# A change to a kernel

A Trainium2 kernel in Tile. Each change is traced through the code before it is run; then its result is given, and at the end why.

## The inputs

From the reference program:

~~~python
D_MODEL = 1024
BATCH = 1
SEQ = 1024
DEPTH = 2
GDN_HEADS = 4
GDN_DK = 128
GDN_DV = 128
GDN_CHUNK = 64
CONV_K = 4
MLA_HEADS = 8
MLA_Q_LORA = 384
MLA_KV_LORA = 256
MLA_NOPE = 128
MLA_ROPE = 64
MLA_DV = 128
ROPE_THETA = 10000.0
Q_BLOCK = 128
LRU_WIDTH = 512
LRU_BLOCKS = 8
LRU_BW = LRU_WIDTH // LRU_BLOCKS
RG_C = 8.0
RMS_EPS = 1e-6
L2_EPS = 1e-6
GDN_WIDTH = GDN_HEADS * GDN_DV
MLA_WIDTH = MLA_HEADS * MLA_DV
MIX_WIDTH = GDN_WIDTH + MLA_WIDTH + LRU_WIDTH
MLA_QK = MLA_NOPE + MLA_ROPE
IN_SPLITS = (GDN_HEADS * GDN_DK, GDN_HEADS * GDN_DK, GDN_WIDTH, GDN_HEADS, GDN_HEADS, GDN_WIDTH,
             MLA_Q_LORA, MLA_KV_LORA, MLA_ROPE, MLA_WIDTH,
             LRU_WIDTH, LRU_WIDTH)
IN_WIDTH = sum(IN_SPLITS)
kernel_name = "hybrid_gdn_mla_rglru_parallel_heads"
~~~

The reference program's inputs, by name, type and shape:

~~~text
x: float32 [1, 1024, 1024]
norm_gain: float32 [2, 1024]
w_in: float32 [2, 1024, 4808]
gdn_conv_w: float32 [2, 4, 1536]
gdn_a_log: float32 [2, 4]
gdn_dt_bias: float32 [2, 4]
gdn_out_norm: float32 [2, 128]
mla_q_norm: float32 [2, 384]
mla_w_uq: float32 [2, 384, 1536]
mla_kv_norm: float32 [2, 256]
mla_w_ukv: float32 [2, 256, 2048]
lru_conv_w: float32 [2, 4, 512]
lru_conv_b: float32 [2, 512]
lru_w_r: float32 [2, 8, 64, 64]
lru_b_r: float32 [2, 512]
lru_w_i: float32 [2, 8, 64, 64]
lru_b_i: float32 [2, 512]
lru_a_param: float32 [2, 512]
w_out: float32 [2, 2048, 1024]
final_norm: float32 [1024]
~~~

## The kernel

This version passes the check below. Parts that the changes do not touch are left out, as marked.

~~~python
import itertools
from contextlib import contextmanager
import numpy as np
import concourse.bass as bass
import concourse.tile as tile
from concourse import mybir
F32 = mybir.dt.float32
F32R = mybir.dt.float32r
AF = mybir.ActivationFunctionType
ALU = mybir.AluOpType
AX = mybir.AxisListType
T = 1024
DM = 1024
L = 2
H2 = 512
EPS = 1e-6
BIG = 1.0e30
C_NG = 0
C_GCONV = 8
C_LCONV = C_GCONV + 48
C_LCB = C_LCONV + 16
C_LBR = C_LCB + 4
C_LBI = C_LBR + 4
C_LAP = C_LBI + 4
C_QN = C_LAP + 4
C_KVN = C_QN + 3
C_ON = C_KVN + 2
C_ALOG = C_ON + 1
C_DTB = C_ALOG + 4
C_FN = C_DTB + 4
NPAR = C_FN + 8
K_ID = 0
K_U = 128
K_H0 = 256
K_H1 = 384
K_MA = 512
K_MT = 640
K_MZ = 768
K_CAUS = 896
K_ONE = 1024
NCON = 1152
MT_MISC = 0
MT_Q = 1
MT_K = 5
MT_V = 9
MT_GZ = 13
MT_MZ = 17
MT_LX = 25
MT_LZ = 29
MT_MQ = 33
MT_MKV = 36
NMT = 38
class Trunk:
    LOW = 20000
    PROJ = 0
    def __init__(self, tc, i, o):
        self.tc, self.nc, self.i, self.o = tc, tc.nc, i, o
    @contextmanager
    def prio(self, d):
        self.tc.cur_priority += d
        yield
        self.tc.cur_priority -= d
    def big(self):
        return self.pb.tile([128, T], F32, name="pbig", tag="pbig")
    def bank(self, tag):
        return self.ps.tile([128, H2], F32, name="ps" + tag, tag=tag)
    def act(self, out, in_, func, **kw):
        self.nc.scalar.activation(out, in_, func, **kw)
    def stt(self, out, in0, s, in1, op0, op1):
        self.nc.vector.scalar_tensor_tensor(out, in0, s, in1, op0, op1)
    def tt(self, out, a, b, op):
        self.nc.vector.tensor_tensor(out, a, b, op)
    def gts(self, out, a, s):
        self.nc.gpsimd.tensor_scalar(out, a, s, 1.0, ALU.mult, ALU.mult)
    def load_w(self, src, nk, cols):
        nc = self.nc
        n = nk * cols
        st = self.pw.tile([128, self.wn], F32, name="wst", tag="wst")
        nc.sync.dma_start(st[:, :n], src.rearrange("p k c -> p (k c)"))
        hi = self.pw.tile([128, self.wn], F32R, name="whi", tag="whi")
        lo = self.pw.tile([128, self.wn], F32R, name="wlo", tag="wlo")
# ... lines 82 to 89 left out
    def mm3(self, out, pairs):
        nc = self.nc
        n = len(pairs)
        for j, (ah, al, bh, bl) in enumerate(pairs):
            nc.tensor.matmul(out, ah, bh, start=(j == 0), stop=False)
            nc.tensor.matmul(out, ah, bl, start=False, stop=False)
            nc.tensor.matmul(out, al, bh, start=False, stop=(j == n - 1))
    def split(self, hi, lo, x, eng=None):
        self.nc.scalar.copy(hi, x)
        (eng or self.nc.vector).tensor_tensor(lo, x, hi.bitcast(F32), ALU.subtract)
    def in_tile(self, l, m):
        hi, lo = self.load_w(self.i["w_in"][l, m], 8, 128)
        p = self.big()
        with self.prio(self.LOW):
            for n in range(2):
                s = slice(n * H2, (n + 1) * H2)
                self.mm3(p[:, s], [(hi[:, k], lo[:, k], self.hh[k][:, s], self.hl[k][:, s]) for k in range(8)])
        return p
    def conv(self, y, p, w, bias=None):
        if bias is None:
            self.act(y, p, AF.Copy, scale=w[:, 3:4])
        else:
            self.act(y, p, AF.Identity, scale=w[:, 3:4], bias=bias)
        for d in (1, 2, 3):
            self.stt(y[:, d:], p[:, : T - d], w[:, 3 - d : 4 - d], y[:, d:], ALU.mult, ALU.add)
    def silu2(self, out, z):
        self.act(out, z, AF.Tanh, scale=0.5)
        self.stt(out, out, 1.0, z, ALU.add, ALU.mult)
    def c4(self, name):
        return self.pa.tile([128, T], F32, name=name, tag="c4", bufs=4)
    def newton(self, r, x):
        self.tt(x, x, r, ALU.mult)
        self.tt(x, x, r, ALU.mult)
        self.nc.vector.tensor_scalar(x, x, -0.5, 1.5, ALU.mult, ALU.add)
        self.tt(r, r, x, ALU.mult)
    def add_squares(self, alloc, acc, x, eng):
        sq = alloc("sq")
        self.act(sq, x, AF.Square)
        if acc is None:
            return sq
        eng.tensor_tensor(acc, acc, sq, ALU.add)
        return acc
# ... lines 132 to 145 left out
    def norm_half(self, alloc, xs, acc, n, gain, tag):
        r = self.rms_bcast(alloc, acc, H2, DM, tag)
        s = slice(n * H2, (n + 1) * H2)
        for k in range(8):
            h = alloc("hf")
            self.stt(h, xs[k], gain[:, k : k + 1], r, ALU.mult, ALU.mult)
            self.split(self.hh[k][:, s], self.hl[k][:, s], h)
    def new_h(self):
        self.hh = [self.ph.tile([128, T], F32R, name="h", tag="h") for _ in range(8)]
        self.hl = [self.ph.tile([128, T], F32R, name="h", tag="h") for _ in range(8)]
    def gates(self, l):
        nc, pa, par = self.nc, self.pg, self.par
# ... lines 158 to 161 left out
        gt = pa.tile([128, 8, 64], F32, name="gt")
# ... lines 163 to 167 left out
        beta = pa.tile([128, 8, 4], F32, name="beta")
        self.act(beta, gt[:, :, 0:4], AF.Tanh, scale=0.5)
        nc.vector.tensor_scalar(beta, beta, 0.5, 0.5, ALU.mult, ALU.add)
        x1 = pa.tile([128, 8, 4], F32, name="x1")
        self.tt(x1, gt[:, :, 32:36], b3(par[:, C_DTB : C_DTB + 4]), ALU.add)
        na = pa.tile([128, 4], F32, name="na")
        self.act(na, par[:, C_ALOG : C_ALOG + 4], AF.Exp)
        sp = pa.tile([128, 8, 4], F32, name="sp")
        self.softplus(sp, x1, "gsp", [128, 8, 4])
        g = pa.tile([128, 8, 4], F32, name="g")
        self.stt(g, sp, -1.0, b3(na), ALU.mult, ALU.mult)
        gf = g.rearrange("p a b -> p (a b)")
        pc = self.bank("pr")
        con = self.con
        for j, c in enumerate((K_U, K_H0, K_H1)):
            nc.tensor.matmul(pc[:, 32 * j : 32 * j + 32], con[:, c : c + 128], gf, start=True, stop=True)
        gs = pa.tile([128, 96], F32, name="gs")
        nc.vector.tensor_copy(gs, pc[:, :96])
        gc = gs[:, 0:32]
        ge = pa.tile([128, 96], F32, name="ge")
        self.act(ge, gs, AF.Exp)
        dec = pa.tile([128, 32], F32, name="dec")
        for c in range(2):
            q = slice(64 * c, 64 * c + 64)
            self.tt(dec[q], gs[q, 32 + 32 * c : 64 + 32 * c], gc[q], ALU.subtract)
        self.act(dec, dec, AF.Exp)
        self.g, self.gc, self.eg, self.egl, self.dec, self.beta = gf, gc, ge[:, 0:32], ge[:, 32:96], dec, beta
    def softplus(self, out, x, tag, shape):
        t = self.pg.tile(shape, F32, name="spt", tag=tag)
        self.act(t, x, AF.Abs)
        self.act(t, t, AF.Exp, scale=-1.0)
        self.act(t, t, AF.Ln, bias=1.0)
        self.stt(out, x, 0.0, t, ALU.max, ALU.add)
    def gdn_qkv(self, l, pr, kind, hd, P):
        nc, pa, par = self.nc, self.pa, self.par
        h = 2 * pr + hd
        p = self.in_tile(l, (MT_Q, MT_K, MT_V)[kind] + h)
        y = pa.tile([128, T], F32, name="kT", tag="kT", bufs=2) if kind == 1 else self.c4("y")
        c0 = C_GCONV + (kind * 4 + h) * 4
        with self.prio(-self.LOW):
# ... lines 208 to 210 left out
            if kind:
                self.stt(y, t, 1.0, y, ALU.add, ALU.mult)
                P["kT" if kind == 1 else "vT"].append(y)
                return
            wq = pa.tile([128, 8, 256], F32, name="wq", tag="wq", bufs=2)
            dst = wq[:, :, 64:192]
            t8 = t.rearrange("p (a b) -> p a b", a=8)
            self.stt(dst, t8, 1.0, y.rearrange("p (a b) -> p a b", a=8), ALU.add, ALU.mult)
            self.act(t8, dst, AF.Square)
        pq = self.bank("pr")
        for u in range(8):
            nc.tensor.matmul(pq[:, u : u + 1], t[:, u * 128 : (u + 1) * 128],
# ... lines 223 to 225 left out
    def gdn_new(self):
        return {"kT": [], "vT": [], "wq": [], "ktok": [], "vtok": [], "attn": [], "u": {}, "kd": {},
                "sq": self.pa.tile([128, 8, 2], F32, name="sqk", tag="sqk", bufs=2)}
    def combos(self, q):
        return [(c, 2 * q + c // 2, c % 2, slice(c * 128, c * 128 + 128)) for c in range(4)]
    def gdn_tok(self, pr, P):
        nc, pa = self.nc, self.pa
        sk = pa.tile([128, 16], F32, name="sk", tag="sk", bufs=2)
        for q in range(4):
            for src, dst in (("kT", "ktok"), ("vT", "vtok")):
                pk = self.bank("pr")
                for c, u, hd, cs in self.combos(q):
                    nc.tensor.transpose(pk[:, cs], P[src][hd][:, u * 128 : u * 128 + 128], self.ident)
                kt = pa.tile([128, H2], F32, name=dst, tag="kv2", bufs=8)
                nc.scalar.copy(kt, pk)
                P[dst].append(kt)
                if src == "kT":
                    j = pa.tile([128, 128], F32, name="junk", tag="junk", bufs=1)
                    for c, u, hd, cs in self.combos(q):
                        self.act(j, kt[:, cs], AF.Square, accum_out=sk[:, q * 4 + c : q * 4 + c + 1])
        sm = lambda n: pa.tile([128, 16], F32, name=n, tag=n, bufs=2)
        rk, br, nbr2, br2e, rq, rq2 = sm("rk"), sm("br"), sm("nbr2"), sm("br2e"), sm("rq"), sm("rq2")
        self.act(rk, sk, AF.Ln, bias=self.eps4)
        self.act(rk, rk, AF.Exp, scale=-0.5)
        col = lambda ap: ap.rearrange("p (t h) -> p t h", h=4)[:, :, 2 * pr : 2 * pr + 2]
        r3 = lambda ap: ap.rearrange("p (t h) -> p t h", h=2)
        self.tt(r3(br), r3(rk), self.beta[:, :, 2 * pr : 2 * pr + 2], ALU.mult)
        self.stt(nbr2, br, -1.0, rk, ALU.mult, ALU.mult)
        self.stt(r3(br2e), r3(nbr2), -1.0, col(self.eg), ALU.mult, ALU.mult)
        nc.vector.tensor_scalar(br, br, 0.5, None, ALU.mult)
        self.act(rq, P["sq"].rearrange("p t h -> p (t h)"), AF.Ln, bias=self.eps4)
        self.act(rq, rq, AF.Exp, scale=-0.5)
        nc.vector.tensor_scalar(rq, rq, 128.0 ** -0.5, None, ALU.mult)
        self.tt(rq2, rq, rq, ALU.mult)
        P["br"], P["br2e"], P["nbr2"], P["rq"], P["rq2"] = br, br2e, nbr2, rq, rq2
    def gdn_pre(self, pr, P, q):
        nc, pa, con = self.nc, self.pa, self.con
        ea = pa.tile([128, H2], F32, name="ea", tag="w1", bufs=1)
        et = pa.tile([128, H2], F32, name="et", tag="w2", bufs=1)
        pg = self.bank("pr")
        for c, u, hd, cs in self.combos(q):
            gj = u * 4 + 2 * pr + hd
            nc.tensor.matmul(pg[:, cs], self.g[:, gj : gj + 1].to_broadcast([128, 128]),
                             con[:, K_U : K_U + 128], start=True, stop=True)
        for c, u, hd, cs in self.combos(q):
            gj = u * 4 + 2 * pr + hd
            self.stt(ea[:, cs], pg[:, cs], self.gc[:, gj : gj + 1], con[:, K_MA : K_MA + 128], ALU.subtract, ALU.add)
        self.act(ea, ea, AF.Exp, scale=-1.0)
        for c, u, hd, cs in self.combos(q):
            gj = u * 4 + 2 * pr + hd
            self.stt(et[:, cs], pg[:, cs], self.gc[:, gj : gj + 1], con[:, K_MT : K_MT + 128], ALU.subtract, ALU.add)
        self.act(et, et, AF.Exp)
        pk = self.bank("pr")
        for c, u, hd, cs in self.combos(q):
            k = P["kT"][hd][:, u * 128 : u * 128 + 128]
            nc.tensor.matmul(pk[:, cs], k, k, start=True, stop=True)
        a = pa.tile([128, H2], F32, name="a", tag="am", bufs=2)
        for c, u, hd, cs in self.combos(q):
            self.stt(a[:, cs], pk[:, cs], P["nbr2"][:, q * 4 + c : q * 4 + c + 1], ea[:, cs], ALU.mult, ALU.mult)
        nc.sync.dma_start(self.dn[pr][:, q * H2 : (q + 1) * H2], a)
        pq = self.bank("pr")
        for c, u, hd, cs in self.combos(q):
            nc.tensor.matmul(pq[:, cs], P["kT"][hd][:, u * 128 : u * 128 + 128], P["wq"][hd][:, u, 64:192], start=True, stop=True)
        at = pa.tile([128, H2], F32, name="at", tag="attn", bufs=4)
        self.tt(at, pq, et, ALU.mult)
        P["attn"].append(at)
    def blocks(self, dram, b):
        return bass.AP(dram.tensor, dram.offset + b * (32 * 2048 + 32), [[128, 16], [2048, 32], [1, 32]])
    def gdn_inverse(self, pr):
        nc, pa = self.nc, self.pa
        nn = pa.tile([128, 32, 32], F32, name="inv", tag="inv", bufs=1)
        tmp = pa.tile([64, 256], F32, name="itmp", tag="itmp", bufs=1)
        n, nt = nn[0:64], nn[64:128]
        for b in range(4):
            nc.sync.dma_start(n[16 * b : 16 * b + 16], self.blocks(self.dn[pr], b))
        nc.vector.memset(n.rearrange("p i j -> p (i j)")[:, 0::33], 1.0)
        for k in range(1, 31):
            m = 31 - k
            t3 = tmp[:, : m * k].rearrange("p (i j) -> p i j", i=m)
            self.tt(t3, n[:, k + 1 :, k : k + 1].to_broadcast([64, m, k]),
                    n[:, k : k + 1, 0:k].to_broadcast([64, m, k]), ALU.mult)
            self.tt(n[:, k + 1 :, 0:k], n[:, k + 1 :, 0:k], t3, ALU.add)
        nc.vector.tensor_copy(nt.rearrange("p j i -> p i j"), n)
        for b in range(4):
            nc.sync.dma_start(self.blocks(self.dn[pr], b), n[16 * b : 16 * b + 16])
            nc.sync.dma_start(self.blocks(self.dz[pr], b), nt[16 * b : 16 * b + 16])
    def gdn_prep(self, pr, P, q):
        nc, pa, con = self.nc, self.pa, self.con
        qs = slice(q * H2, (q + 1) * H2)
        M = pa.tile([128, H2], F32, name="mt", tag="am", bufs=2)
        nc.sync.dma_start(M, self.dn[pr][:, qs])
        TT = pa.tile([128, H2], F32, name="tq", tag="tmat", bufs=1)
        nc.sync.dma_start(TT, self.dz[pr][:, qs])
        bv = pa.tile([128, H2], F32, name="bv", tag="bv", bufs=1)
        bk = pa.tile([128, H2], F32, name="bk", tag="bk", bufs=1)
        kd = pa.tile([128, H2], F32, name="kd", tag="kd", bufs=2)
        for c, u, hd, cs in self.combos(q):
            j = q * 4 + c
            gj = u * 4 + 2 * pr + hd
            self.gts(bv[:, cs], P["vtok"][q][:, cs], P["br"][:, j : j + 1])
            self.gts(bk[:, cs], P["ktok"][q][:, cs], P["br2e"][:, j : j + 1])
            self.gts(kd[:, cs], P["ktok"][q][:, cs], self.dec[:, gj : gj + 1])
        pz = self.bank("pr")
        for c, u, hd, cs in self.combos(q):
            nc.tensor.matmul(pz[:, cs], M[:, cs], TT[:, cs], start=True, stop=True)
        z = pa.tile([128, H2], F32, name="z", tag="w1", bufs=1)
        q4 = lambda ap: ap.rearrange("p (c j) -> p c j", c=4)
        self.tt(q4(z), q4(pz), con[:, K_MZ : K_MZ + 128].unsqueeze(1).to_broadcast([128, 4, 128]), ALU.mult)
        py = self.bank("pr")
        for c, u, hd, cs in self.combos(q):
            nc.tensor.matmul(py[:, cs], M[:, cs], z[:, cs], start=True, stop=True)
        tf = pa.tile([128, H2], F32, name="tf", tag="w2", bufs=1)
        self.tt(tf, py, TT, ALU.add)
        pw = self.bank("pr")
        for c, u, hd, cs in self.combos(q):
            nc.tensor.matmul(pw[:, cs], bk[:, cs], tf[:, cs], start=True, stop=True)
        for hd in range(2):
            base = P["wq"][hd][:, 2 * q : 2 * q + 2, 0:64]
            dst = bass.AP(base.tensor, base.offset, [list(base.ap[0]), list(base.ap[1]), [192, 2], [1, 64]])
            nc.scalar.copy(dst, pw.rearrange("p (u h c j) -> p u h c j", u=2, h=2, c=2)[:, :, hd])
        pu = self.bank("pr")
        for c, u, hd, cs in self.combos(q):
            nc.tensor.matmul(pu[:, cs], tf[:, cs], bv[:, cs], start=True, stop=True)
        uu = pa.tile([128, H2], F32, name="uu", tag="uu", bufs=2)
        nc.scalar.copy(uu, pu)
        P["u"][q], P["kd"][q] = uu, kd
    def gdn_scan(self, pr, P, q):
        nc, pa = self.nc, self.pa
        if q == 0:
            P["S"] = [pa.tile([128, 128], F32, name="S", tag="S", bufs=4) for _ in range(2)]
            for s in P["S"]:
                nc.gpsimd.memset(s, 0.0)
        S, uu, kd = P["S"], P["u"][q], P["kd"][q]
        o = pa.tile([128, H2], F32, name="oq", tag="oq", bufs=2)
        for ul in range(2):
            u = 2 * q + ul
            vn = pa.tile([128, 256], F32, name="vn", tag="vn", bufs=2)
            oq = pa.tile([128, 256], F32, name="qs", tag="qs", bufs=2)
            for par in range(2):
                r0 = 64 * par
                mine, other = slice(r0, r0 + 64), slice(64 - r0, 128 - r0)
                pS = self.bank("sc")
                pD = self.bank("sc")
                hs = [(hd, slice(hd * 128, hd * 128 + 128), u * 4 + 2 * pr + hd) for hd in range(2)]
                for hd, cs, gj in hs:
                    nc.tensor.matmul(pS[:, cs], P["wq"][hd][:, u, 128 * par : 128 * par + 128], S[hd], start=True, stop=True)
                self.tt(vn[mine, :], uu[mine, ul * 256 : ul * 256 + 256], pS[mine, :256], ALU.subtract)
                for hd, cs, gj in hs:
                    cq = slice((ul * 2 + hd) * 128, (ul * 2 + hd) * 128 + 128)
                    nc.tensor.matmul(pD[:, cs], kd[mine, cq], vn[mine, cs], start=True, stop=True)
                for hd, cs, gj in hs:
                    self.stt(S[hd], S[hd], self.egl[:, 32 * par + gj : 32 * par + gj + 1], pD[:, cs], ALU.mult, ALU.add)
                nc.scalar.copy(oq[mine, :], pS[other, 0:256])
            pO = self.bank("pr")
            for hd in range(2):
                cs = slice(hd * 128, hd * 128 + 128)
                cq = slice((ul * 2 + hd) * 128, (ul * 2 + hd) * 128 + 128)
                nc.tensor.matmul(pO[:, cs], P["attn"][q][:, cq], vn[:, cs], start=True, stop=True)
            for hd in range(2):
                cs = slice(hd * 128, hd * 128 + 128)
                cq = slice((ul * 2 + hd) * 128, (ul * 2 + hd) * 128 + 128)
                gj = u * 4 + 2 * pr + hd
                self.stt(o[:, cq], oq[:, cs], self.eg[:, gj : gj + 1], pO[:, cs], ALU.mult, ALU.add)
        jk = pa.tile([128, 128], F32, name="junk", tag="junk", bufs=1)
        ms = pa.tile([128, 4], F32, name="ms", tag="ms", bufs=2)
        for c, u, hd, cs in self.combos(q):
            self.act(jk, o[:, cs], AF.Square, accum_out=ms[:, c : c + 1])
        f4 = slice(4 * q, 4 * q + 4)
        self.tt(ms, ms, P["rq2"][:, f4], ALU.mult)
        self.act(ms, ms, AF.Ln, scale=1.0 / 128.0, bias=self.eps)
        self.act(ms, ms, AF.Exp, scale=-0.5)
        self.tt(ms, ms, P["rq"][:, f4], ALU.mult)
        for c, u, hd, cs in self.combos(q):
            self.gts(o[:, cs], o[:, cs], ms[:, c : c + 1])
        pt = self.bank("pr")
        for c, u, hd, cs in self.combos(q):
            j = hd * 256 + (c // 2) * 128
            nc.tensor.transpose(pt[:, j : j + 128], o[:, cs], self.ident)
        gz = pa.tile([128, H2], F32, name="gzh", tag="gzh", bufs=1)
        for hd in range(2):
            nc.sync.dma_start(gz[:, hd * 256 : hd * 256 + 256], self.gzd[2 * pr + hd][:, q * 256 : q * 256 + 256])
        self.stt(gz, pt, self.onh, gz, ALU.mult, ALU.mult)
        for hd in range(2):
            nc.sync.dma_start(self.oad[2 * pr + hd][:, q * 256 : q * 256 + 256], gz[:, hd * 256 : hd * 256 + 256])
    def gate_split(self, p, scal, z, oh, ol):
        f = self.pf.tile([128, H2], F32, name="of", tag="of", bufs=2)
        self.stt(f, p, scal, z, ALU.mult, ALU.mult)
        self.split(oh, ol, f, self.nc.gpsimd)
    def gate_tile(self, l, m, dst):
        p = self.in_tile(l, m)
        z = self.c4("z")
        with self.prio(-self.LOW):
            self.silu2(z, p)
        self.nc.sync.dma_start(dst, z)
    def lru_params(self, l):
        nc, par = self.nc, self.par
        c8 = self.pg.tile([128, 4], F32, name="c8")
        n = self.pg.tile([128, 4], F32, name="nlap")
        nc.vector.tensor_scalar(n, par[:, C_LAP : C_LAP + 4], -1.0, None, ALU.mult)
        self.softplus(c8, n, "lsp", [128, 4])
        c8n = self.pg.tile([128, 4], F32, name="c8n")
        nc.vector.tensor_scalar(c8n, c8, -8.0, None, ALU.mult)
        nc.vector.tensor_scalar(c8, c8, 8.0, None, ALU.mult)
        self.c8, self.c8n = c8, c8n
    def lru(self, l):
        nc, pa, par = self.nc, self.pa, self.par
        st, res = [], []
        for m in range(4):
            p = self.in_tile(l, MT_LX + m)
            u = pa.tile([128, T], F32, name="u", tag="lu", bufs=4)
            with self.prio(-self.LOW):
                self.conv(u, p, par[:, C_LCONV + 4 * m : C_LCONV + 4 * m + 4], bias=par[:, C_LCB + m : C_LCB + m + 1])
            uh = pa.tile([128, T], F32R, name="uh", tag="uh", bufs=1)
            ul = pa.tile([128, T], F32R, name="ul", tag="ul", bufs=1)
            self.split(uh, ul, u, nc.gpsimd)
            hi, lo = self.load_w(self.i["w_lru"][l, m], 2, 128)
            gt = []
            for k in range(2):
                t = pa.tile([128, T], F32, name="lg", tag=("lr", "li")[k], bufs=4)
                cb = (C_LBR, C_LBI)[k] + m
                for n in range(2):
                    s = slice(n * H2, (n + 1) * H2)
                    pg = self.bank("sc")
                    self.mm3(pg, [(hi[:, k], lo[:, k], uh[:, s], ul[:, s])])
                    self.act(t[:, s], pg, AF.Sigmoid, bias=par[:, cb : cb + 1])
                gt.append(t)
            r, ii = gt
            self.tt(u, u, ii, ALU.mult)
            th = ii
            self.act(th, r, AF.Tanh, scale=self.c8[:, m : m + 1])
            st.append((u, r, th))
        for m in range(4):
            u, a, th = st[m]
            self.act(a, a, AF.Exp, scale=self.c8n[:, m : m + 1])
            a2 = pa.tile([128, T], F32, name="a2", tag="lt", bufs=2)
            self.act(a2, a, AF.Square)
            self.stt(th, a2, 1.0, th, ALU.add, ALU.mult)
        for m in range(4):
            u, a, th = st[m]
            self.act(th, th, AF.Sqrt)
            self.tt(u, u, th, ALU.mult)
            nc.vector.tensor_tensor_scan(th, a, u, 0.0, ALU.mult, ALU.add)
        for m in range(4):
            p = self.in_tile(l, MT_LZ + m)
            z = pa.tile([128, T], F32, name="lz", tag="lt", bufs=2)
            with self.prio(-self.LOW):
                self.silu2(z, p)
            oh = pa.tile([128, T], F32R, name="oh", tag="lo", bufs=8)
            ol = pa.tile([128, T], F32R, name="ol", tag="lo", bufs=8)
            for n in range(2):
                s = slice(n * H2, (n + 1) * H2)
                self.gate_split(st[m][2][:, s], 0.5, z[:, s], oh[:, s], ol[:, s])
            res.append((oh, ol))
        oa = []
        for h in range(4):
            f = pa.tile([128, T], F32, name="oaf", tag="li", bufs=4)
            nc.sync.dma_start(f, self.oad[h])
            oh = pa.tile([128, T], F32R, name="oah", tag="lu", bufs=4)
            ol = pa.tile([128, T], F32R, name="oal", tag="lr", bufs=4)
# ... lines 485 to 487 left out
    def lat_q(self, l):
        nc, par = self.nc, self.par
        acc = None
        for m in range(3):
            p = self.in_tile(l, MT_MQ + m)
            f = self.c4("mqf")
            with self.prio(-self.LOW):
                self.act(f, p, AF.Copy, scale=par[:, C_QN + m : C_QN + m + 1])
                nc.sync.dma_start(self.latd[m], f)
                acc = self.add_squares(self.c4, acc, p, nc.gpsimd)
            yield
        pq = self.bank("pr")
        for t in range(8):
            nc.tensor.matmul(pq[:, t : t + 1], acc[:, t * 128 : t * 128 + 128], self.con[:, K_ONE : K_ONE + 1], start=True, stop=True)
        ms = self.pg.tile([128, 8], F32, name="msq")
        sq = self.pg.tile([128, 8], F32, name="scq")
        nc.vector.tensor_scalar(ms, pq[:, :8], 1.0 / 384.0, EPS, ALU.mult, ALU.add)
        self.act(sq, ms, AF.Ln)
        self.act(sq, sq, AF.Exp, scale=-0.5)
        self.newton(sq, ms)
        nc.vector.tensor_scalar(sq, sq, 192.0 ** -0.5, None, ALU.mult)
        self.scq = sq
    def lat_kv(self, l):
        nc, par = self.nc, self.par
        raw, acc = [], None
        for m in range(2):
            p = self.in_tile(l, MT_MKV + m)
            f = self.c4("mkvf")
            with self.prio(-self.LOW):
                nc.scalar.copy(f, p)
                acc = self.add_squares(self.c4, acc, p, nc.gpsimd)
            raw.append(f)
            if m == 0:
                yield
        r = self.rms_bcast(self.c4, acc, T, 256, "pr", fine=True)
        for m in range(2):
            self.stt(raw[m], raw[m], par[:, C_KVN + m : C_KVN + m + 1], r, ALU.mult, ALU.mult)
            nc.sync.dma_start(self.latd[3 + m], raw[m])
        yield
    def split_latents(self):
        nc, lat = self.nc, self.ph
        self.mqs, self.mkvs = [], []
        for m in (3, 4, 0, 1, 2):
            f = lat.tile([128, T], F32, name="latf", tag="h")
            nc.sync.dma_start(f, self.latd[m])
            hi = lat.tile([128, T], F32R, name="lh", tag="h")
            lo = lat.tile([128, T], F32R, name="ll", tag="h")
            self.split(hi, lo, f, nc.gpsimd if m % 2 else None)
            (self.mqs if m < 3 else self.mkvs).append((hi, lo))
        cs = lat.tile([128, T], F32, name="cos", tag="h")
        sn = lat.tile([128, T], F32, name="sin", tag="h")
        nc.sync.dma_start(cs, self.i["rope"][0])
        nc.sync.dma_start(sn, self.i["rope"][1])
        self.cos, self.sin = cs, sn
        kx = lat.tile([128, T], F32, name="kx", tag="h")
        nc.sync.dma_start(kx[0:64], self.krd)
        kp = lat.tile([128, T], F32R, name="kp", tag="h")
        kl = lat.tile([128, T], F32R, name="kl", tag="h")
        for n in range(2):
            s = slice(n * H2, (n + 1) * H2)
            kr = self.rope(kx[0:64, s], 64, s)
            nc.scalar.copy(kp[0:64, s], kr)
            nc.scalar.copy(kp[64:128, s], kr)
            self.tt(kl[0:64, s], kr, kp[0:64, s].bitcast(F32), ALU.subtract)
        self.kp, self.kl = kp, kl
    SWAP = [j ^ 1 for j in range(32)]
    def rope(self, x, n, s):
        nc = self.nc
        w = self.ph.tile([128, 2, H2], F32, name="rw", tag="h")
        sw, rt = w[:n, 0], w[:n, 1]
        nc.vector.stream_shuffle(sw, x, self.SWAP)
        self.tt(rt, x, self.cos[:n, s], ALU.mult)
        nc.gpsimd.tensor_tensor(sw, sw, self.sin[:n, s], ALU.mult)
        nc.gpsimd.tensor_tensor(rt, rt, sw, ALU.add)
        return rt
    def halves(self, tag, bufs):
        return [self.pc.tile([128, H2], F32R, name=tag, tag=tag, bufs=bufs) for _ in range(2)]
    def attn_q_rope(self, l, pr, res):
# ... lines 566 to 568 left out
        for n in range(2):
            s = slice(n * H2, (n + 1) * H2)
            p = self.bank("pj")
            with self.prio(self.PROJ):
                self.mm3(p, [(hi[:, k], lo[:, k], self.mqs[k][0][:, s], self.mqs[k][1][:, s]) for k in range(3)])
            y = self.rope(p, 128, s)
            for hd in range(2):
                src = y[64 * hd : 64 * hd + 64]
                q = res[hd][n]
                nc.scalar.copy(q[0:64], src)
                self.tt(q[64:128], src, q[0:64].bitcast(F32), ALU.subtract)
            yield
    def attn_proj(self, src, w, nk, tag, bufs, res):
        hi, lo = self.load_w(w, nk, 128)
        for n in range(2):
            s = slice(n * H2, (n + 1) * H2)
            h, lw = self.halves(tag, bufs)
            p = self.bank("pj")
            with self.prio(self.PROJ):
                self.mm3(p, [(hi[:, k], lo[:, k], src[k][0][:, s], src[k][1][:, s]) for k in range(nk)])
            with self.prio(-self.LOW):
                self.split(h, lw, p)
            res.append((h, lw))
            yield
    def attn_v(self, l, pr, V):
        hi, lo = self.load_w(self.i["w_uv"][l, pr], 2, 256)
        for b in range(4):
# ... lines 596 to 602 left out
            vh = self.pc.tile([128, H2], F32R, name="vh", tag="v", bufs=8)
            vl = self.pc.tile([128, H2], F32R, name="vl", tag="v", bufs=8)
            with self.prio(-self.LOW):
                self.split(vh, vl, p)
            V.append((vh, vl))
            yield
    def attn_scores(self, sb, q, qr, k, P):
        nc, pc, con = self.nc, self.pc, self.con
        qh, ql = q[sb]
        for qi in range(4):
            qb = sb * 4 + qi
            qs = slice(qi * 128, qi * 128 + 128)
            w = 128 * (qb + 1)
            pieces = [(0, w)] if w <= H2 else [(0, w // 2), (w // 2, w)]
            n = len(pieces)
            mx = pc.tile([128, 8], F32, name="mx", tag="mx", bufs=6)
            S = []
            for j, (k0, k1) in enumerate(pieces):
                ps = self.pb.tile([128, H2], F32, name="pS", tag="S")
                a = k0
                while a < k1:
                    e = min(k1, (a // H2 + 1) * H2)
                    kh, kl = k[a // H2]
                    ks = slice(a % H2, (e - 1) % H2 + 1)
                    out = ps[:, a - k0 : e - k0]
                    nc.tensor.matmul(out, qh[:, qs], kh[:, ks], start=True, stop=False)
# ... lines 629 to 633 left out
                if j == n - 1:
                    dg = ps[:, k1 - k0 - 128 : k1 - k0]
                    self.tt(dg, dg, con[:, K_CAUS : K_CAUS + 128], ALU.add)
                S.append(ps[:, : k1 - k0])
                nc.vector.tensor_reduce(mx[:, j : j + 1], S[j], AX.X, ALU.max, negate=True)
            sc = self.scq[:, qb : qb + 1]
            if n == 2:
                self.stt(mx[:, 2:3], mx[:, 0:1], mx[:, 1:2], sc, ALU.min, ALU.mult)
            else:
                self.tt(mx[:, 2:3], mx[:, 0:1], sc, ALU.mult)
            pt = self.pp.tile([128, 512 * (sb + 1)], F32, name="P", tag=f"P{2 * (sb + 1)}", bufs=4)
            for j, (k0, k1) in enumerate(pieces):
                self.act(pt[:, k0:k1], S[j], AF.Exp, scale=sc, bias=mx[:, 2:3], accum_out=mx[:, 3 + j : 4 + j])
            if n == 2:
                self.tt(mx[:, 3:4], mx[:, 3:4], mx[:, 4:5], ALU.add)
            nc.vector.reciprocal(mx[:, 5:6], mx[:, 3:4])
            self.gts(pt[:, :w], pt[:, :w], mx[:, 5:6])
            P.append(pt)
            yield
    def attn_out(self, h, sb, P, V, oh, ol):
        nc, pc = self.nc, self.pc
        s = slice(sb * H2, (sb + 1) * H2)
        mz = pc.tile([128, H2], F32, name="mz", tag="mzh", bufs=1)
        nc.sync.dma_start(mz, self.mzd[h][:, s])
        po = self.bank("po")
        nkb = 4 * sb + 4
        for kb in range(nkb):
            q0 = max(0, kb - 4 * sb)
            tp = self.bank("tp")
            for qi in range(q0, 4):
                nc.tensor.transpose(tp[:, qi * 128 : qi * 128 + 128], P[qi][:, kb * 128 : kb * 128 + 128], self.ident)
            th = pc.tile([128, H2], F32R, name="pth", tag="pth", bufs=2)
            tl = pc.tile([128, H2], F32R, name="ptl", tag="ptl", bufs=2)
            w = slice(q0 * 128, H2)
            self.split(th[:, w], tl[:, w], tp[:, w])
            vh, vl = V[kb // 2]
            v0 = (kb % 2) * 256 + (h % 2) * 128
            vs = slice(v0, v0 + 128)
            nc.tensor.matmul(po[:, w], vh[:, vs], th[:, w], start=(kb == 0), stop=False)
            nc.tensor.matmul(po[:, w], vl[:, vs], th[:, w], start=False, stop=False)
            nc.tensor.matmul(po[:, w], vh[:, vs], tl[:, w], start=False, stop=(kb == nkb - 1))
            if kb < nkb - 1:
                yield
        self.gate_split(po, 0.5, mz, oh[:, s], ol[:, s])
    def out_tile(self, hi, lo, ops, n, tag, xt, xin, xout):
        nc = self.nc
        s = slice(n * H2, (n + 1) * H2)
        nc.sync.dma_start(xt, xin[:, s])
        p = self.bank(tag)
        with self.prio(self.OUTP):
            self.mm3(p, [(hi[:, k], lo[:, k], a[:, s], b[:, s]) for k, (a, b) in enumerate(ops)])
        with self.prio(-self.LOW):
            self.tt(xt, p, xt, ALU.add)
        if xout is not None:
            nc.sync.dma_start(xout[:, s], xt)
    def out_proj(self, wsrc, ops, xin, xout, tag):
        for m in range(8):
            hi, lo = self.load_w(wsrc[m], len(ops), 128)
            for n in range(2):
                xt = self.px.tile([128, H2], F32, name="xt", tag="xt")
                self.out_tile(hi, lo, ops, n, tag, xt, xin[m], xout[m])
                yield
    def out_proj_last(self, wsrc, ops, xin, xout, alloc):
        for n in range(2):
            xs, acc = [], None
            for m in range(8):
                hi, lo = self.load_w(wsrc[m], len(ops), 128)
                xt = self.pc.tile([128, H2], F32, name="xk", tag=("q", "qr")[n] if m < 6 else "k", bufs=6 if m < 6 else 8)
                self.out_tile(hi, lo, ops, n, "pj", xt, xin[m], xout and xout[m])
                with self.prio(-self.LOW):
                    acc = self.add_squares(alloc, acc, xt, (self.nc.gpsimd, self.nc.vector)[n])
                xs.append(xt)
            yield n, xs, acc
    def load_par(self, l):
        self.par = self.pg.tile([128, NPAR], F32, name="par", tag="par", bufs=2)
        self.nc.sync.dma_start(self.par, self.i["par"][l])
    def build(self):
        tc, nc, i = self.tc, self.nc, self.i
        PS = bass.MemoryType.PSUM
        DR = bass.MemoryType.DRAM
        sb = lambda name, bufs=1: tc.tile_pool(name=name, bufs=bufs, reuse_waits="tile")
        ps = lambda name, bufs: tc.tile_pool(name=name, bufs=bufs, space=PS, reuse_waits="tile")
        with sb("pk") as pk, sb("pg") as self.pg, sb("pf", 2) as self.pf, sb("ph", 16) as self.ph, \
                tc.tile_pool(name="pd", bufs=1, space=DR) as self.pd:
            self.con = pk.tile([128, NCON], F32, name="con")
            ep = pk.tile([128, 2], F32, name="ep")
# ... lines 720 to 722 left out
            dr = lambda name, p=128, n=T: self.pd.tile([p, n], F32, name=name)
            self.mzd = [dr(f"mzd{h}") for h in range(8)]
            self.gzd = [dr(f"gzd{h}") for h in range(4)]
            self.oad = [dr(f"oad{h}") for h in range(4)]
            self.latd = [dr(f"latd{m}") for m in range(5)]
            self.krd = dr("krd", 64)
# ... lines 729 to 731 left out
            with sb("p0") as p0, ps("ps0", 2) as self.ps:
                xs = []
                for n in range(2):
                    xs.append([p0.tile([128, H2], F32, name=f"x0_{n}_{k}") for k in range(8)])
                    for k in range(8):
                        nc.sync.dma_start(xs[n][k], i["x"][k][:, n * H2 : (n + 1) * H2])
                    if n == 0:
                        nc.sync.dma_start(self.con, i["con"])
                        self.ident = self.con[:, K_ID : K_ID + 128]
                        self.load_par(0)
                zz = p0.tile([128, H2], F32, name="zz")
                nc.gpsimd.memset(zz, 0.0)
                for d in self.dz:
                    for q in range(4):
                        nc.sync.dma_start(d[:, q * H2 : (q + 1) * H2], zz)
                al = lambda name: p0.tile([128, H2], F32, name=name, tag=name, bufs=6)
                for n in range(2):
# ... lines 749 to 753 left out
            for l in range(L):
# ... lines 755 to 758 left out
                        self.phase_a(l)
                    with sb(f"pl{l}") as self.pa, sb(f"px{l}", 3) as self.px:
                        for _ in self.out_proj(i["w_o1"][l], self.lru(l), xin, xd[0], "pr"):
                            pass
                with sb(f"pp{l}") as self.pp, sb(f"px{l}c", 2) as self.px, sb(f"pw{l}c", 2) as self.pw, \
                        sb(f"pc{l}") as self.pc, ps(f"pb{l}c", 3) as self.pb, ps(f"po{l}c", 1) as self.p1, \
                        ps(f"pj{l}c", 2) as self.pj, ps(f"pt{l}c", 2) as self.pt:
                    self.wn = 512
                    self.phase_c(l, xd)
                xin = xd[-1]
    def phase_a(self, l):
        self.OUTP = self.LOW
        self.onh = self.pg.tile([128, 1], F32, name="onh")
        self.nc.vector.tensor_scalar(self.onh, self.par[:, C_ON : C_ON + 1], 0.5, None, ALU.mult)
        self.gates(l)
        self.lru_params(l)
        def qkv(pr, P):
            for kind in (1, 2, 0):
                for hd in range(2):
                    self.gdn_qkv(l, pr, kind, hd, P)
                    yield
        def gate(ms, dst):
            for m, d in zip(ms, dst):
                self.gate_tile(l, m, d)
                yield
        P = [None, None]
        P[0] = self.gdn_new()
        for _ in qkv(0, P[0]):
            pass
        gz = [gate([MT_GZ + 2 * pr, MT_GZ + 2 * pr + 1], self.gzd[2 * pr : 2 * pr + 2]) for pr in range(2)]
        mz = gate([MT_MZ + h for h in range(8)], self.mzd)
        def fill0():
            yield from gz[0]
            yield from mz
            P[1] = self.gdn_new()
            yield from qkv(1, P[1])
        def fill1():
            yield from gz[1]
            yield from self.lat_q(l)
            yield from self.lat_kv(l)
        for pr, fill, n in ((0, fill0(), self.FILL[0]), (1, fill1(), self.FILL[1])):
            def go(k):
                for _ in range(k):
                    next(fill, None)
            Q = P[pr]
            self.gdn_tok(pr, Q)
            go(n[0])
            for q in range(4):
                self.gdn_pre(pr, Q, q)
                go(n[1])
            self.gdn_inverse(pr)
            go(n[2])
            self.gdn_prep(pr, Q, 0)
            go(n[3])
            for q in range(4):
                if q < 3:
                    self.gdn_prep(pr, Q, q + 1)
                self.gdn_scan(pr, Q, q)
                go(n[4])
            go(99)
    FILL = ((1, 1, 4, 0, 1), (1, 0, 4, 0, 1))
    def phase_c(self, l, xd):
        nc, i = self.nc, self.i
        pools = {"tp": self.pt, "pj": self.pj, "po": self.p1}
        self.bank = lambda tag: pools[tag].tile([128, H2], F32, name="ps" + tag, tag=tag)
        self.OUTP = self.PROJ
        self.split_latents()
        al = lambda name: self.pc.tile([128, H2], F32, name=name, **{
            "sq": dict(tag="pth", bufs=2), "rb": dict(tag="mzh", bufs=1), "hf": dict(tag="v", bufs=8)}[name])
        q, k, qr, V, ops = ([[] for _ in range(9)] for _ in range(5))
        def proj_q(h):
            return self.attn_proj(self.mqs, i["w_uq"][l, h], 3, "q", 6, q[h])
        def proj_k(h):
            return self.attn_proj(self.mkvs, i["w_uk"][l, h], 2, "k", 8, k[h])
        def weave(*streams):
            at = sorted(((j + 0.5) / n, a) for a, (g, n) in enumerate(streams) for j in range(n))
            for _, a in at:
                next(streams[a][0], None)
            for g, n in streams:
                for _ in g:
                    pass
        def chain(*gens):
            for g in gens:
                yield from g
        for g in (proj_k(0), self.attn_q_rope(l, 0, qr[0]), proj_q(0)):
            for _ in g:
                pass
        pv, outp = iter(()), iter(())
        for h in range(8):
            pr = h // 2
            ops[h] = tuple(self.pc.tile([128, T], F32R, name="o", tag="ob", bufs=6) for _ in range(2))
            for sb in range(2):
                P = []
# ... lines 852 to 854 left out
                elif h % 2 == 0:
                    if pr:
                        outp = self.out_proj(i["w_o2"][l, pr - 1], ops[h - 2 : h], xd[pr - 1], xd[pr], "pj")
                    pj = (chain(itertools.islice(outp, 8), proj_q(h + 1)), 10 if pr else 2)
                elif sb == 0:
                    pj = (outp, 8)
# ... lines 861 to 873 left out
        else:
            for n, xs, acc in self.out_proj_last(i["w_o2"][l, 3], ops[6:8], xd[3], None, al):
                s = slice(n * H2, (n + 1) * H2)
                r = self.rms_bcast(al, acc, H2, DM, "po")
                for k in range(8):
                    f = al("hf")
                    self.stt(f, xs[k], self.par[:, C_FN + k : C_FN + k + 1], r, ALU.mult, ALU.mult)
                    nc.sync.dma_start(self.o["y"][k][:, s], f)
        del self.bank
def rope_order():
    p = np.empty(64, np.int64)
    p[0::2] = np.arange(32)
    p[1::2] = np.arange(32, 64)
    return p
# ... lines 888 to 890 left out
    same = (j // 64) == (i // 64)
# ... lines 892 to 907 left out
def kblocks(w, nk, cols):
    a = w.reshape(w.shape[0], nk, 128, w.shape[2] // cols, cols)
    return np.ascontiguousarray(a.transpose(0, 3, 2, 1, 4))
def lay_out(inp):
# ... lines 912 to 915 left out
    sp = np.cumsum([0, 512, 512, 512, 4, 4, 512, 384, 256, 64, 1024, 512, 512])
    gq, gk, gv, gb, ga, gz, mq, mkv, mkr, mz, lx, lz = [w[:, :, sp[n] : sp[n + 1]] for n in range(12)]
    z28 = np.zeros((L, DM, 28), np.float32)
    misc = np.concatenate([mkr[:, :, rope_order()], gb, z28, ga, z28], axis=2)
    a["w_in"] = kblocks(np.concatenate([misc, gq, gk, gv, gz, mz, lx, lz, mq, mkv], axis=2), 8, 128)
    par = np.zeros((L, 128, NPAR), np.float32)
    t = lambda v: v.reshape(L, -1, 128).transpose(0, 2, 1)
# ... lines 923 to 954 left out
def kernel(**inputs):
    import concourse.bacc as bacc
    from concourse.bass_utils import run_bass_kernel_spmd
    arrays = {"in_" + k: v for k, v in lay_out(inputs).items()}
    nc = bacc.Bacc("TRN2", target_bir_lowering=False, num_devices=1)
    ins = {k[3:]: nc.dram_tensor(k, v.shape, mybir.dt.from_np(v.dtype), kind="ExternalInput").ap() for k, v in arrays.items()}
    out = nc.dram_tensor("out_y", (8, 128, T), F32, kind="ExternalOutput").ap()
    with tile.TileContext(nc) as tc:
        Trunk(tc, ins, {"y": out}).build()
    r = run_bass_kernel_spmd(nc, [arrays], core_ids=[0])
    y = np.asarray(r.results[0]["out_y"]).reshape(DM, T).T
    return np.ascontiguousarray(y).reshape(1, T, DM)
~~~

## The check

Each version is built for the chip and then run in the instruction-level simulator with its race detector on. The run must end, and the outputs must be finite and agree with the reference within bounds. A version can fail by a data race, a semaphore race, a deadlock, NaN or inf, wrong values, a read of memory that it has not written, or a refusal by the build. The simulator fills memory that was never written with NaN and refuses most reads of bytes that still belong to an earlier tile. Tile gives a tile its slot at its first write; tiles of one tag take their slots in the order in which the code first writes them, while other ready work may be reordered; a deadlock over slots is found when the kernel is built.

## Change 1, to the kernel above

~~~diff
--- before.py
+++ after.py
@@ -789,11 +789,12 @@
         mz = gate([MT_MZ + h for h in range(8)], self.mzd)
         def fill0():
             yield from gz[0]
-            yield from mz
+            yield from itertools.islice(mz, 8 - 4)
             P[1] = self.gdn_new()
             yield from qkv(1, P[1])
         def fill1():
             yield from gz[1]
+            yield from mz
             yield from self.lat_q(l)
             yield from self.lat_kv(l)
         for pr, fill, n in ((0, fill0(), self.FILL[0]), (1, fill1(), self.FILL[1])):
~~~

### Trace

1. Hunk 1, in `fill0`: `yield from mz` becomes `yield from itertools.islice(mz, 8 - 4)`, so four `gate_tile` items instead of eight come before `P[1] = self.gdn_new()` and `qkv(1, P[1])`. Touched: tag "c4" (4 slots), "pbig", weight tags, `mzd[0..3]`; the later items shift earlier, with tags "kT" (2), "c4", "wq" (2), bank "pr". Hunk 2, in `fill1`: `yield from mz` runs the remaining four items after `gz[1]` and before `lat_q`, writing `mzd[4..7]`.

2. Is the shared generator consistent? `islice(mz, 4)` stops after four values without pulling a fifth, and `mz` stays referenced by the closure. `fill1` resumes it with `MT_MZ + 4` and `mzd[4]`. `go(99)` drains `fill1`, whose items are 2 + 4 + those of `lat_q` and `lat_kv`, well under 99. All eight `mzd` tensors are written before `phase_c` reads them. This closes.

3. Item counts of `fill0`. Before: gz 1-2, mz 3-10, kT 11-12, vT 13-14, wq 15-16. Now: gz 1-2, mz 3-6, kT 7-8, vT 9-10, wq 11-12. `FILL[0] = (1, 1, 4, 0, 1)`: item 1 after `gdn_tok`; items 2-5 in the four `gdn_pre` trips; items 6-9 after `gdn_inverse`; none after `gdn_prep(0)`; items 10, 11, 12, 13 at the ends of loop trips q = 0, 1, 2, 3; then the rest.

4. Does the earlier "kT" of pair 1 collide? Items 7-8 come after `gdn_inverse`. The last reads of pair 0's `kT` are the `pk` and `pq` matmuls in `gdn_pre` with q = 3, already written in the code. The two slots can be released by earlier work, so this closes.

5. Does "c4" overflow? Items 9-10 hold two slots as `vT` until `gdn_tok(1)`. Item 11 needs `y`; the source of `t` is in left-out lines, but `y` plus one more would make four. `gdn_prep` and `gdn_scan` allocate no "c4". No cycle arises from this tag alone.

6. "wq" has `bufs=2`, and pair 0 holds both slots. Formerly item 15 was created in `go(99)`, after `gdn_scan(0, P, 3)`. Now item 11 is created at the end of trip q = 1. Still to come in the code for pair 0 are `gdn_prep` with q = 3, which writes `P["wq"][hd][:, 2 * q : 2 * q + 2, 0:64]` (u = 6, 7), and scans 2 and 3, which read `P["wq"][hd][:, u, 128 * par : 128 * par + 128]` for u = 4..7. So the new tile's first write, `self.stt(dst, t8, 1.0, ...)`, must wait until all of these have finished.

7. Can those later accesses run while that write waits? Item 11 continues with `self.act(t8, dst, AF.Square)`, then `pq = self.bank("pr")` and `nc.tensor.matmul(pq[:, u : u + 1], t[:, u * 128 : (u + 1) * 128],`. The matmul reads `t` after the square, hence after `dst`. So the first write of this "pr" tile depends on the new wq slot.

8. In trip q = 2, `gdn_prep(0, Q, 3)` calls `self.bank("pr")` for `pz`, `py`, `pw` and `pu`. Tiles of one tag are first written in code order, so `pz` cannot take its slot before item 11's `pq`. `py`, `pw` depend on `pz` through `z` and `tf`. The copy of `pw` into pair 0's `wq` is one of the accesses that must finish before pair 0's slot is free.

9. The chain closes: new `wq` write → release of pair 0's `wq` → `nc.scalar.copy(dst, pw...)` with q = 3 → `pw` → `pz` → item 11's `pq` → `Square` of `dst` → new `wq` write. The priority shift `self.prio(-self.LOW)` changes preference among ready work only; nothing in the circle becomes ready. More "pr" banks would not matter, since the first-write order alone links them.

10. Does a left-out line break the circle? Lines 208-210 precede the wq allocation, and line 223 completes the matmul call already printed. The `dst` write, the square, the `pq` operand `t` and both `bufs=2` are printed. Item 12 in trip q = 2 repeats the pattern for head 1.

11. Remaining place: in `fill1` the four gate items allocate one "c4" tile each and send it to DRAM before `lat_q` starts its accumulator, so nothing is held across them. This closes.

12. The `mz` handover is sound, but moving pair 1's q items ahead of pair 0's last prep and scans makes a slot cycle between "wq" and "pr" on every schedule. The forecast is a deadlock found when the kernel is built.

Verdict before the run: it deadlocks (chance of passing: 4 in 100).

### Result

The version deadlocked.

~~~text
DeadlockException: Deadlock detected!
Tile onh_9865 (needed by I-9866, InstTensorScalarPtr from kernel.py::772) is waiting for a slot of tag 'onh' (without tag= or offset=, a tile's tag is its name) of pool 'pg' (bufs=1); all of that tag's slots are held by onh_340.
Tile c8_9977 (needed by I-9984, InstTensorScalarPtr from kernel.py::70) is waiting for a slot of tag 'c8' (without tag= or offset=, a tile's tag is its name) of pool 'pg' (bufs=1); all of that tag's slots are held by c8_452.
Tile gzh_2438 (needed by I-2439, InstDMACopy from kernel.py::406) is waiting for a slot of tag 'gzh' (without tag= or offset=, a tile's tag is its name) of pool 'pa0' (bufs=1); all of that tag's slots are held by gzh_2283.
Tile wq_2149 (needed by I-2150, InstTensorScalarPtr from kernel.py::70) is waiting for a slot of tag 'wq' (without tag= or offset=, a tile's tag is its name) of pool 'pa0' (bufs=2); all of that tag's slots are held by wq_778, wq_853.
Tile y_2344 (needed by I-2345, InstActivation from kernel.py::68) is waiting for a slot of tag 'c4' of pool 'pa0' (bufs=4); all of that tag's slots are held by th_2147, y_1711, y_1952, y_2142.
Tile pbig_2818 (needed by I-2819, InstMatmult from kernel.py::94) is waiting for a slot of tag 'pbig' (without tag= or offset=, a tile's tag is its name) of pool 'pb0' (bufs=2); all of that tag's slots are held by pbig_2295, pbig_2543.
Tile whi_2932 (needed by I-2934, InstTensorCopy from kernel.py::86) is waiting for a slot of tag 'whi' (without tag= or offset=, a tile's tag is its name) of pool 'pw0' (bufs=2); all of that tag's slots are held by whi_2814, whi_2873.
Tile wst_3226 (needed by I-3227, InstDMACopy from kernel.py::79) is waiting for a slot of tag 'wst' (without tag= or offset=, a tile's tag is its name) of pool 'pw0' (bufs=2); all of that tag's slots are held by wst_2930, wst_2989.
If the tiles on a line above must be live at the same time, raise bufs= for their tag or give some of them another tag.
[cut]
~~~

## Trying a fix

Steps 6 to 9 found it: `wq_2149`, item 11's tile, waits while `wq_778` and `wq_853` hold both slots; `y_2344` is item 12's. A repair must start items 11 and 12 after `gdn_scan(0, Q, 3)`; lowering one `FILL[0]` count does this without more SBUF.

~~~diff
--- before.py
+++ after.py
@@ -818,5 +818,5 @@
                 go(n[4])
             go(99)
-    FILL = ((1, 1, 4, 0, 1), (1, 0, 4, 0, 1))
+    FILL = ((1, 1, 1, 0, 1), (1, 0, 4, 0, 1))
     def phase_c(self, l, xd):
         nc, i = self.nc, self.i
~~~

The counts now give 1 + 4 + 1 + 4 = 10 items before `go(99)`: two gz, four mz, two kT and two vT. Both wq items follow every access of pair 0, so the circle is cut. The kT items come after all `gdn_pre` calls, and the vT items leave two "c4" slots. No tile grows. What remains is a fault hidden in the shifted `fill1`, whose gate tiles are short-lived; that seems unlikely. Chance of passing: 93 in 100.

The patched version passed the check.

The run confirms that the lower count clears the deadlock; it was not run on a chip, and no other count was tried. The patch cures the fault and keeps the gate move, but gives up three of the four filler items after `gdn_inverse`. "A repair must start items 11 and 12 after `gdn_scan(0, Q, 3)`" is too strong: `bufs=4` for "wq" would also break the circle, if SBUF has room. The circle itself runs through `gdn_prep` with q = 3, whose copy into `wq` needs "pr" tiles; the matmuls of `gdn_scan` that read `wq` write "sc" tiles. A count of 2, not run, would also place items 11 and 12 after the last scan.

## Why change 1 failed

The rule is the check's own: tiles of one tag are first written in code order, and a slot is free only after the last use of its old tile. No access that must finish before the slot of pair 0's `wq` is free may therefore depend on a "pr" tile first written after one that waits for that slot.

Before the change the q items were 15 and 16. Both ran in `go(99)`, after the last prep and scan of pair 0, so no access to pair 0's `wq` depended on a "pr" tile written after theirs.

On a chip. The build stops while the instructions are being ordered, so no program exists and nothing reaches a chip.

The trace in hindsight. Steps 6 to 9 decided it, and the message bears out their "wq" end. Three steps are false in a detail. Step 3 says "items 10, 11, 12, 13 at the ends of loop trips", but the changed `fill0` holds 2 + 4 + 6 = 12 items, so the call after trip q = 3 finds none; item 11's place is unaffected. Step 6 makes the new tile wait for the accesses of both heads, but one free slot needs only those of one head's tile; the copy with q = 3 is among them for either head. Step 10 says that item 12 "repeats the pattern", but item 12 comes after `gdn_prep(0, Q, 3)`, and the only accesses to pair 0's `wq` still to be written are the reads of scan 3, whose matmuls write "sc"; item 11 is what closes the circle. Step 5 inferred the source of `t` from left-out lines; the message confirms it, with th_2147 among the four "c4" holders beside three `y` tiles. Step 8's "pr" link is supported by the code but not named in the printed message, and the passing patched version agrees with it.

To carry over. When fewer filler items precede a generator that opens the next group's tiles, recount the trip where each tile is first written. Check that no access to the slot's old tile still to be written depends on a shared tag, here "pr", whose earlier tile waits for that slot.
